# A change to a kernel

A Trainium2 kernel in raw Bass. Each change is traced through the code before it is run; then its result is given, and at the end why.

## The inputs

From the reference program:

~~~python
D_MODEL = 1024
BATCH = 1
SEQ = 512
DEPTH = 2
N_META = 16
NORM_EPS = 1e-6
SSM_D_INNER = 2 * D_MODEL
SSM_HEAD_DIM = 64
SSM_HEADS = SSM_D_INNER // SSM_HEAD_DIM
SSM_GROUPS = 4
SSM_HEADS_PER_GROUP = SSM_HEADS // SSM_GROUPS
SSM_STATE = 128
SSM_CONV = 4
SSM_CHUNK = 256
SSM_CONV_DIM = SSM_D_INNER + 2 * SSM_GROUPS * SSM_STATE
SSM_IN_DIM = SSM_D_INNER + SSM_CONV_DIM + SSM_HEADS
SB_HEAD_DIM = 64
SB_HEADS = D_MODEL // SB_HEAD_DIM
SB_WIDTH = SB_HEADS * SB_HEAD_DIM
SB_Q_BLOCK = 128
D_FF = 256 * ((8 * D_MODEL // 3 + 255) // 256)
FFN_CONV = 3
CHUNK = 64
LEFT_CHUNKS = 8
BAND = LEFT_CHUNKS + 1
ATTN_HEAD_DIM = 64
ATTN_HEADS = D_MODEL // ATTN_HEAD_DIM
MAX_REL = 256
DN_HEAD_DIM = 128
DN_HEADS = D_MODEL // DN_HEAD_DIM
DN_WIDTH = DN_HEADS * DN_HEAD_DIM
CONV_K = 4
D_FF_2 = 4 * D_MODEL
EPS = 1e-6
N_MIXERS = 2
N_ATTN_LAYERS = (DEPTH + 1) // 2
N_DN_LAYERS = DEPTH // 2
_drawn_inputs = setup_inputs
def setup_inputs(seed=0):
    out = dict(first_inputs(seed))
    for name, value in second_inputs(seed + 1).items():
        if name != "x":
            out[name + "_2"] = value
    return out
def setup_inputs(seed=0):
    import zlib
    import numpy as np
    out = dict(_drawn_inputs(seed))
    spreads = {}
    factors = {'kv_norm': 4.79,
     'sb_norm': 8.0,
     'ffn_norm': 2.884,
     'ffn_conv_b': 2.796,
     'attn_norm_2': 8.0,
     'attn_rel_bias_2': 4.111,
     'dn_norm_2': 3.619,
     'dn_head_norm_2': 6.276,
     'mlp_norm_2': 3.118,
     'final_norm_2': 2.872}
    for name, (base, spread) in spreads.items():
        noise = np.random.default_rng([zlib.crc32(name.encode()), seed]).standard_normal(out[name].shape)
        drawn = base * np.exp(spread * noise) if base else spread * noise
        out[name] = jnp.asarray(drawn.astype(out[name].dtype))
    for name, factor in factors.items():
        out[name] = (out[name] * factor).astype(out[name].dtype)
    return out
~~~

## The kernel

This version passes the check below. Parts that the changes do not touch are left out, as marked.

~~~python
from contextlib import ExitStack
import concourse.bass as bass
from concourse import mybir
F32 = mybir.dt.float32
F32R = mybir.dt.float32r
ACT = mybir.ActivationFunctionType
ALU = mybir.AluOpType
AX = mybir.AxisListType.X
P = 128
D = 1024
KT = D // P
META = 16
SEQ = 512
# ... lines 14 to 75 left out
def build_program(nc, slabs, params, x_in, rel_in, consts_in, out):
    ctx = ExitStack()
    with ctx:
        sems = {}
        def S(name):
            if name not in sems:
                sems[name] = ctx.enter_context(nc.semaphore(name))
            return sems[name]
# ... lines 84 to 104 left out
        mh, M0 = padded("mid_hi", KT, F32R)
        ml, M1 = padded("mid_lo", KT, F32R)
        X, X0 = place("mix_x", [P, 16, LA])
# ... lines 108 to 112 left out
        v_tmp, _ = padded("v_tmp", KT, at=M0)
        zd_t, _ = padded("zd_t", KT, at=M1)
# ... lines 115 to 134 left out
        ps = ctx.enter_context(nc.psum_tensor("ps", [P, 8, 512], F32))
# ... lines 136 to 146 left out
        def col(name, k=0, rows=slice(0, P)):
            return par[rows, PARAM_AT[name] + k:PARAM_AT[name] + k + 1]
# ... lines 149 to 162 left out
        def slab_hi(act, s, i=0):
            n = s + AHEAD
            act.wait_ge(S(f"w_loaded{n % RING}"), 16 * (n // RING + 1) + 16 * i)
            act.activation(w_high[:, n % RING, :], w_raw[:, n % RING, :], ACT.Copy).then_inc(S("w_hi"), 1)
        def slab_lo(dve, s, i=0):
            n = s + AHEAD
            dve.wait_ge(S("w_hi"), n + 1 + 4 * i)
            dve.tensor_tensor(w_low[:, n % RING, :], w_raw[:, n % RING, :],
                              w_high[:, n % RING, :].bitcast(F32), ALU.subtract).then_inc(S("w_lo"), 1)
        def lows_begin(eng, name):
            eng.wait_ge(S("w_lo"), SLAB0[name] + AHEAD)
# ... lines 174 to 176 left out
        def steps(eng, name, body, lastloop=False):
# ... lines 178 to 221 left out
        def blocks_pe(pe, s, bank, hi, lo, b0, b1, k0, start, stop, T=LA):
# ... lines 223 to 277 left out
        def split_lo(dve, xi, kt, gain, T, gk=0):
            dve.wait_ge(S("x_hi"), KT * xi + kt + 1)
            dve.scalar_tensor_tensor(xl[:, kt, 0:T], hv(kt, T), gain_col(gain, gk + kt),
                                     xh[:, kt, 0:T].bitcast(F32), ALU.mult, ALU.subtract).then_inc(S("x_lo"), 1)
# ... lines 282 to 304 left out
        def join_square(act, u):
# ... lines 306 to 308 left out
            act.activation(dst, hv(u, SEQ), ACT.Square, scale=col("final_norm", u)).then_inc(S("join_sq"), 1)
# ... lines 310 to 314 left out
        def residual_act(act, name, T, n=None, split=None, join=False, first=0):
            s0, kgs = SLAB0[name], KGS[name]
            for u in range(KT):
# ... lines 318 to 327 left out
                elif n == 9:
# ... lines 329 to 334 left out
                    act.activation(hv(u, T), hv(u, T), ACT.Copy, scale=col("final_norm_2", u)).then_inc(S("y_gain"), 1)
# ... lines 336 to 380 left out
        def ffn_dve(dve, layer, n, split):
# ... lines 382 to 385 left out
            for r, k in enumerate(FFN_ROUNDS):
# ... lines 387 to 390 left out
                def hid_lo(q, i):
                    dve.wait_ge(S("mid_hi"), mid0 + q + 1 + 2 * i)
                    dve.tensor_tensor(tile_of(ml, q + 2 * i, TD), t1[:, q, 0:TD], tile_of(mh, q + 2 * i, TD).bitcast(F32),
                                      ALU.subtract).then_inc(S("mid_lo"), 1)
# ... lines 395 to 415 left out
        def ffn_act(act, layer, n, n_next, split):
# ... lines 417 to 420 left out
            for r, k in enumerate(FFN_ROUNDS):
# ... lines 422 to 426 left out
                def body(j, i):
# ... lines 428 to 434 left out
                    else:
                        act.wait_ge(S("hidden"), g0 + q + 1 + 2 * i)
                        act.activation(tile_of(mh, q + 2 * i, TD), t1[:, q, 0:TD], ACT.Copy).then_inc(S("mid_hi"), 1)
# ... lines 438 to 445 left out
        def mlp_dve(dve, layer, n, split):
            stats_dve(dve, n)
            for r in range(MT // KT):
                name = f"mlp{layer}_up{r}"
                mid0, u0 = MID0[f"mlp{layer}"] + KT * r, 32 * layer + KT * r
                def hid_lo(j, i):
                    dve.wait_ge(S("mid_hi"), mid0 + j + 1 + 4 * i)
                    dve.wait_ge(S("squared"), u0 + j + 1 + 4 * i)
                    dve.tensor_tensor(ml[:, bass.ds(j + 4 * i, 1), 0:SEQ].rearrange("p a t -> p (a t)"),
                                      t2[:, j % 2, 0:SEQ],
                                      mh[:, bass.ds(j + 4 * i, 1), 0:SEQ].rearrange("p a t -> p (a t)").bitcast(F32),
                                      ALU.subtract).then_inc(S("mid_lo"), 1)
# ... lines 458 to 773 left out
        def ssd_act(act):
# ... lines 775 to 826 left out
            def group_hi(g, f):
                t = 4 * g + f
                act.wait_ge(S("hg_full"), t + 1)
                act.activation(hg_hi[:, t, :], X[:, t, :], ACT.Copy).then_inc(S("hg_hi"), 1)
            def take_prep(g, k):
# ... lines 832 to 842 left out
                act.activation(dst, src, ACT.Copy).then_inc(S("ssd_prep_taken"), 1)
            def square_y(g, f):
# ... lines 845 to 850 left out
                act.activation(sqb[:] if f else gsq[g % 2][:], X[:, t, :], ACT.Square).then_inc(S("ssd_gsq"), 1)
            for j in range(XT):
                if j:
                    slab_hi(act, Z0 + j)
                if j == 2:
                    act.preload_act_table_set("natural_log_exp_and_others")
                    softplus_act(act, sem, 0, dt_in[R2, :], col("ssd_dt_bias", 0, R2), row_e, row_l)
                    act.activation(nega[R2, :], col("ssd_a_log", 0, R2), ACT.Exp).then_inc(sem, 1)
                    for rows, k in ((R32, 0), (R_LO, SSM_HEADS), (R_NONE, 0)):
                        act.activation(pick_r[rows, :], ident[rows, k:k + SSM_HEADS], ACT.Copy)
                    act.activation(sel_r[:], ident, ACT.Copy).then_inc(S("ssd_split"), 1)
# ... lines 862 to 919 left out
        def ssd_dve(dve):
# ... lines 921 to 931 left out
            def step_size(first, last):
                softplus_dve(dve, sem, 0, S("ssd_softplus"), 3, dt_in[R2, :], col("ssd_dt_bias", 0, R2), row_e, row_l,
                             row_u, row_m, dt_rows[R2, :], first, last)
            def decay_rows():
# ... lines 936 to 948 left out
                dve.tensor_scalar(later_r[:], causal, 1.0, BIG, ALU.subtract, ALU.mult).then_inc(S("ssd_split"), 1)
# ... lines 950 to 1012 left out
            def add_into(p):
                dve.wait_ge(S("ssd_y_taken"), p + 1)
                dve.tensor_tensor(X[:, p, P:LA], X[:, p, P:LA], into[:, p % 2, :], ALU.add).then_inc(S("ssd_gated"), 1)
            def gate_y(p):
# ... lines 1017 to 1019 left out
                dve.tensor_tensor(X[:, p, :], X[:, p, :], z_t[:, p, :], ALU.mult).then_inc(S("ssd_gated"), 1)
# ... lines 1021 to 1025 left out
            def group_lo(g, f):
                t = 4 * g + f
                dve.wait_ge(S("hg_hi"), t + 1)
                dve.tensor_tensor(hg_lo[:, t, :], X[:, t, :], hg_hi[:, t, :].bitcast(F32),
                                  ALU.subtract).then_inc(S("hg_lo"), 1)
# ... lines 1031 to 1340 left out
        def sb_act(act):
            stats_act(act, 2, LA)
            for j in range(KT):
# ... lines 1344 to 1348 left out
                act.activation(mh[:, j, :], h[:, j, :], ACT.Copy, scale=col("sb_norm", j)).then_inc(S("x_hi"), 1)
# ... lines 1350 to 1388 left out
            def out_hi(p):
                act.wait_ge(S("sb_values"), p + 1)
                for bk, c, l0, m in O_PIECES:
                    op = act.activation(o_hi[:, p, l0:l0 + m], ps[:, o_bank(p) + bk, c:c + m], ACT.Copy)
                op.then_inc(S("sb_o_hi"), 1)
            act.activation(tri_r[:], neg_tri, ACT.Copy).then_inc(S("sb_tri"), 1)
# ... lines 1395 to 1416 left out
        def sb_dve(dve):
            stats_dve(dve, 2)
            for j in range(KT):
# ... lines 1420 to 1422 left out
                dve.scalar_tensor_tensor(ml[:, j, :], h[:, j, :], col("sb_norm", j), mh[:, j, :].bitcast(F32),
                                         ALU.mult, ALU.subtract).then_inc(S("x_lo"), 1)
# ... lines 1425 to 1454 left out
            def softplus_lo(hh, parts=range(3)):
                for k in parts:
# ... lines 1457 to 1459 left out
                    for high, o, e, part in SP_SPLIT:
                        if part == k:
                            op = dve.tensor_tensor(sp_lo[:, hh % 3, o:e], sp_t[:, hh % 3, o:e], high.bitcast(F32), ALU.subtract)
                    op.then_inc(S("sb_sp_lo"), 1)
            def out_lo(p):
                dve.wait_ge(S("sb_o_hi"), p + 1)
                for bk, c, l0, m in O_PIECES:
                    op = dve.tensor_tensor(o_lo[:, p, l0:l0 + m], ps[:, o_bank(p) + bk, c:c + m],
                                           o_hi[:, p, l0:l0 + m].bitcast(F32), ALU.subtract)
                op.then_inc(S("sb_o"), 1)
# ... lines 1470 to 1478 left out
            for rows in (sp_t[:, :, LOFF[4]:LPK], B[:, 4, :]):
                op = dve.memset(rows, 0.0)
# ... lines 1481 to 1493 left out
            for p in range(KT):
# ... lines 1495 to 1518 left out
                out_lo(p)
# ... lines 1520 to 1589 left out
        def join_state(dve, kt):
            dve.wait_ge(S("join_rstd"), 1)
            dve.wait_ge(S("x_lo"), 48)
            dve.scalar_tensor_tensor(hv(kt, SEQ), hv(kt, SEQ), col("final_norm", kt), rvar[:, 0:SEQ],
# ... lines 1594 to 1622 left out
        def rel_pe(pe):
# ... lines 1624 to 1638 left out
            def scores(hh):
# ... lines 1640 to 1646 left out
                def block(i):
# ... lines 1648 to 1650 left out
                    else:
                        q, k = X[own, f, P * i:P * i + P], X[own, 8 + f, 0:n]
# ... lines 1653 to 1684 left out
            def out_tile(r, u):
# ... lines 1686 to 1691 left out
                mm = blocks_pe(pe, s, out_bank(r, u), mh, ml, 4 * (u % 2), 4 * (u % 2) + 4, 4 * r, True, True, SEQ)
# ... lines 1693 to 1707 left out
            for hh in range(NH):
                if hh + 1 < NH:
                    scores(hh + 1)
                for k in range(3):
# ... lines 1712 to 1718 left out
                    elif k == 1:
# ... lines 1720 to 1723 left out
                        elif hh % 2:
# ... lines 1725 to 1728 left out
        def rel_act(act):
# ... lines 1730 to 1739 left out
            def take_t(hh):
# ... lines 1741 to 1743 left out
                act.activation(probT[:, hh % 2, 0:512], ps[:, 3, :], ACT.Copy).then_inc(S("rel_ta"), 1)
            def out_hi(p):
                act.wait_ge(S("rel_values"), p + 1)
                act.activation(mh[:, p, 0:SEQ], ps[:, O_BANK, :], ACT.Copy).then_inc(S("rel_o_hi"), 1)
            exps(0)
            for hh in range(NH):
# ... lines 1750 to 1756 left out
                if hh % 2 == 0 and hh:
                    out_hi(hh // 2 - 1)
                if hh == NH - 1:
                    out_hi(hh // 2)
# ... lines 1761 to 1765 left out
        def rel_dve(dve):
            slab_lo(dve, SR)
            join_dve(dve)
            def take_unit(n):
# ... lines 1770 to 1772 left out
                if kind == 0:
                    op = dve.tensor_tensor(X[:, 8 + f, 0:SEQ], src, rstd[:, 0:SEQ], ALU.mult)
                elif kind == 1:
                    op = dve.scalar_tensor_tensor(X[:, f, 0:SEQ], src, 0.125, rstd[:, 0:SEQ], ALU.mult, ALU.mult)
# ... lines 1777 to 1817 left out
            def out_lo(p):
                dve.wait_ge(S("rel_o_hi"), p + 1)
                dve.tensor_tensor(ml[:, p, 0:SEQ], ps[:, O_BANK, :], mh[:, p, 0:SEQ].bitcast(F32),
                                  ALU.subtract).then_inc(S("rel_o"), 1)
# ... lines 1822 to 1845 left out
            for hh in range(NH):
# ... lines 1847 to 1858 left out
                if hh % 2 == 0 and hh:
                    out_lo(hh // 2 - 1)
                if hh == NH - 1:
                    out_lo(hh // 2)
                elif hh % 2:
# ... lines 1864 to 1880 left out
        DH = 8
        CH = 4
        take = scratch("dn_", A0, A_SIZE)
        k_tok = take("k_tok", CH, D)
        big = [take(f"big{i}", CH, P) for i in range(8)]
        t1a = [sb(f"dn_t{i}", CH, P, at=at) for i, at in enumerate(
            [T1_AT, T1_AT + 2048, T2_AT, T2_AT + 2048, PAD_AT, PAD_AT + 2048, CACC_AT, CACC_AT + 2048])]
        take_c = scratch("dnc_", C0, C_SIZE)
        big += t1a + [take_c("c0", CH, P), take_c("c1", CH, P)]
# ... lines 1890 to 1893 left out
        gc_tok = take_b("gc_tok", CH, DH)
        be_tok = take_b("be_tok", CH, DH)
        nbe_tok = take_b("nbe_tok", CH, DH)
        glast = [take_b(f"glast{z}", CH) for z in range(2)]
        eglast = [take_b(f"eglast{z}", CH) for z in range(2)]
        kfac = [take_b(f"kfac{z}", CH) for z in range(2)]
        dneg = take_b("dneg", 1)
        KB, QG, BV, DM, LT, PM, XM, XTM, KD = range(9)
        buf = [big[0:9], big[9:18]]
        R8, RB = slice(0, DH), slice(32, 32 + DH)
        osq = [sqa, rstd]
# ... lines 1905 to 1913 left out
        def l2_square(act, u):
# ... lines 1915 to 1917 left out
            act.activation(l2_buf[u], X[:, l2_tile(u), 0:SEQ], ACT.Square).then_inc(S("l2_sq"), 1)
        row_buf = [zd_t[R8, 3 + k, 0:SEQ] for k in range(5)]
        ab_t, g_rows = sqb, rvar
        def kc(hh, c):
            return X[:, 8 + hh, P * c:P * c + P]
        HALF_P = P // 2
        DN_TOP, DN_LOW = slice(0, HALF_P), slice(HALF_P, P)
        DN_PARTS = 2
        DN_CP = CH // DN_PARTS
        DN_STEP = 2 // DN_PARTS
        def dn_packed(t, q, rows=slice(0, P)):
            return t[rows, DN_CP * q:DN_CP * q + DN_CP, 0:HALF_P]
        def dn_packed_bank(bank, q, rows=slice(0, P)):
            return ps[rows, bank, HALF_P * DN_CP * q:HALF_P * DN_CP * (q + 1)].rearrange("p (a b) -> p a b", b=HALF_P)
        def dn_turn_bank(b0, q):
            return b0 + (2 if DN_PARTS == 1 else 2 * q)
        dn_ident = levels[:, 6, 0:HALF_P]
        def dn_over_chunks(m):
            return m.rearrange("p (o n) -> p o n", o=1).to_broadcast((P, CH, HALF_P))
        def dn_pe(pe):
# ... lines 1938 to 1944 left out
            def after_z(j):
# ... lines 1946 to 1950 left out
                if 1 <= j <= 4:
# ... lines 1952 to 1955 left out
                    to_tokens(lambda f: v_tmp[:, f, :], j - 1, 1, 2)
                elif j == 5:
                    pe.wait_ge(S("vtok_taken"), 4)
                    pe.wait_ge(S("dn_scan"), CH)
                    pe.wait_ge(S("dn_softplus"), 5)
                    for c in range(CH):
                        pe.transpose(ps[:, 1, 8 * c:8 * c + 8], g_rows[R8, P * c:P * c + P], ident[R8, R8])
                    for c in range(CH):
                        mm = pe.transpose(ps[:, 3, 8 * c:8 * c + 8], ab_t[RB, P * c:P * c + P], ident[RB, RB])
                    mm.then_inc(S("dn_rows_t"), 1)
                elif j == 6:
                    pe.wait_ge(S("dn_tok"), 2)
                    pe.wait_ge(S("l2_done"), 8)
                    to_tokens(lambda f: X[:, 8 + f, :], 0, *K_BANKS[0])
                elif j == 7:
                    pe.wait_ge(S("l2_ln"), 16)
                    for i in (1, 3, 2):
                        if i == 3:
                            pe.wait_ge(S("k_tokens"), 1)
                        to_tokens(lambda f: X[:, 8 + f, :], i, *K_BANKS[i])
# ... lines 1976 to 1979 left out
            def out_sums(pr):
                for z in range(2):
                    pe.wait_ge(S("dn_osq"), 2 * pr + z + 1)
                    pe.wait_ge(S("dn_kb"), min(2 * pr + 2 + z + 1, DH))
                    pe.matmul(ps[:, 4 * z + 1, :], ones[:, 0:P], osq[z][:, 0:SEQ], start=True, stop=True)\
                      .then_inc(S("dn_osum"), 1)
            for pr in range(DH // 2):
                both = [(z, 2 * pr + z, 4 * z, buf[z]) for z in range(2)]
                for z, hh, b0, w in both:
                    if pr:
                        pe.wait_ge(S("dn_vnew"), 8 * (pr - 1) + 6 + z + 1)
                    elif z:
                        pe.wait_ge(S("vtok_taken"), 6)
                    pe.matmul(ps[:, b0, :], ident[R8, hh:hh + 1].to_broadcast((DH, P)), g_rows[R8, 0:SEQ],
                              start=True, stop=True)
                    pe.matmul(ps[:, b0 + 1, :], ident[RB, 32 + hh:33 + hh].to_broadcast((DH, P)), ab_t[RB, 0:SEQ],
                              start=True, stop=True).then_inc(S("dn_bc"), 1)
                for z, hh, b0, w in both:
                    pe.wait_ge(S("dn_kb"), hh + 1)
                    if pr:
                        pe.wait_ge(S("dn_oraw"), hh - 1)
                        pe.wait_ge(S("dn_state"), 6 * (pr - 1) + 4 + z + 1)
                    for c in range(CH):
                        pe.matmul(ps[:, b0 + 2, P * c:P * c + P], kc(hh, c), w[KB][:, c, :], start=True, stop=True)
                    for c in range(CH):
                        mm = pe.matmul(ps[:, b0 + 3, P * c:P * c + P], kc(hh, c), X[:, hh, P * c:P * c + P],
                                       start=True, stop=True)
                    mm.then_inc(S("dn_kk"), 1)
                def dn_turn(bank, c, a, parts=(DN_TOP, DN_LOW)):
                    for r in parts:
                        mm = pe.matmul(ps[r, bank, HALF_P * c:HALF_P * c + HALF_P], a[r, c, 0:HALF_P], ident[r, r],
                                       start=True, stop=True, skip_group_check=True)
                    return mm
                def dn_block(bank, c, a, b):
                    for r in (DN_TOP, DN_LOW):
                        mm = pe.matmul(ps[r, bank, HALF_P * c:HALF_P * c + HALF_P], a[r, c, 0:HALF_P], b[r, c, 0:HALF_P],
                                       start=True, stop=True, skip_group_check=True)
                    return mm
                for z, hh, b0, w in both:
                    pe.wait_ge(S("dn_l0"), hh + 1)
                    for c in range(CH):
# ... lines 2021 to 2024 left out
                for k in range(1, 6):
                    for z, hh, b0, w in both:
# ... lines 2027 to 2029 left out
                        for q in range(DN_PARTS):
                            pe.wait_ge(S("dn_xm"), 24 * pr + 4 * (k - 1) + 2 * z + DN_STEP * (q + 1))
                            for c in range(DN_CP * q, DN_CP * q + DN_CP):
                                mm = dn_block(b0 + 2 * q, c, w[KB], w[XM])
                            mm.then_inc(S("dn_pw"), DN_STEP)
                    for z, hh, b0, w in both:
# ... lines 2036 to 2041 stand in the diff
                            for c in range(DN_CP * q, DN_CP * q + DN_CP):
                                mm = dn_block(b0 + 1 + 2 * q, c, w[DM], w[XTM])
                            mm.then_inc(S("dn_px"), DN_STEP)
                    for z, hh, b0, w in both:
                        for q in range(DN_PARTS):
                            pe.wait_ge(S("dn_xt"), 28 * pr + 4 * k + 2 * z + DN_STEP * (q + 1))
                            for c in range(DN_CP * q, DN_CP * q + DN_CP):
                                mm = dn_turn(dn_turn_bank(b0, q), c, w[XTM], (DN_TOP, DN_LOW) if k < 5 else (DN_TOP,))
                            mm.then_inc(S("dn_pt"), DN_STEP)
                for z, hh, b0, w in both:
                    for q in range(DN_PARTS):
                        pe.wait_ge(S("dn_xm"), 24 * pr + 20 + 2 * z + DN_STEP * (q + 1))
                        for c in range(DN_CP * q, DN_CP * q + DN_CP):
                            mm = pe.matmul(ps[DN_LOW, b0 + 2 * q, HALF_P * c:HALF_P * c + HALF_P], w[LT][DN_TOP, c, HALF_P:P], w[XM][DN_TOP, c, 0:HALF_P],
                                           start=True, stop=True, skip_group_check=True)
                        mm.then_inc(S("dn_pw"), DN_STEP)
                for z, hh, b0, w in both:
                    for q in range(DN_PARTS):
                        pe.wait_ge(S("dn_w"), 24 * pr + 20 + 2 * z + DN_STEP * (q + 1))
                        pe.wait_ge(S("dn_low"), 4 * pr + 2 * z + DN_STEP * (q + 1))
                        for c in range(DN_CP * q, DN_CP * q + DN_CP):
                            mm = pe.matmul(ps[DN_TOP, b0 + 1 + 2 * q, HALF_P * c:HALF_P * c + HALF_P], w[DM][DN_LOW, c, 0:HALF_P], w[XTM][DN_LOW, c, DN_LOW],
                                           start=True, stop=True, skip_group_check=True)
                        mm.then_inc(S("dn_px"), DN_STEP)
                for c in range(CH):
                    if c:
                        for z, hh, b0, w in both:
# ... lines 2069 to 2074 stand in the diff
                            pe.wait_ge(S("dn_resid"), 6 * pr + 2 * (c - 1) + z + 1)
# ... lines 2076 to 2082 stand in the diff
                        pe.wait_ge(S("dn_vnew"), 8 * pr + 2 * c + z + 1)
                        pe.matmul(ps[:, b0 + 3, 0:P], w[KD][:, c, :], vnew[z][:], start=True, stop=True).then_inc(S("dn_sp"), 1)
                    for z, hh, b0, w in both:
                        pe.wait_ge(S("dn_vnew"), 8 * pr + 2 * c + z + 1)
                        mm = pe.matmul(ps[:, b0 + 2, P * c:P * c + P], vnew[z][:], w[PM][:, c, :], start=c == 0, stop=True)
                        if c == CH - 1:
                            mm.then_inc(S("dn_sp"), 1)
            out_sums(DH // 2 - 1)
            pe.wait_ge(S("dn_oln"), DH)
            pe.wait_ge(S("dn_o"), 1)
            gemm(pe, "dn_out", mh, ml, SEQ, ready=(S("dn_o"), 0))
        def dn_act(act):
# ... lines 2095 to 2097 left out
            conv_stage_act(act, "dn_qk", 24, None, CONV0["dn_in"], SEQ, lambda k: tile_of(X, k, SEQ))
            def values_body(j):
# ... lines 2100 to 2103 left out
                act.activation(v_tmp[:, j, 0:SEQ], cacc[:, j % 2, 0:SEQ], ACT.Silu).then_inc(S("conv_used"), 1)
# ... lines 2105 to 2114 left out
            for j in range(KT):
                if j:
                    slab_hi(act, SLAB0["dn_z"] + j)
                if j == 0:
                    act.preload_act_table_set("natural_log_exp_and_others")
                    softplus_act(act, sem, 0, ab_t[R8, 0:SEQ], col("dn_dt_bias_2", 0, R8), row_buf[0], row_buf[1])
                    act.activation(dneg[R8, :], col("dn_a_log_2", 0, R8), ACT.Exp).then_inc(sem, 1)
                    act.activation(ab_t[RB, 0:SEQ], ab_t[RB, 0:SEQ], ACT.Sigmoid).then_inc(sem, 1)
                elif j in (2, 3, 5, 6):
# ... lines 2124 to 2129 left out
            def z_gates():
                for j in range(KT):
                    act.wait_ge(S("tile_taken"), taken("dn_z", j, 0))
                    act.activation(zd_t[:, j, 0:SEQ], zd_t[:, j, 0:SEQ], ACT.Silu).then_inc(S("dn_z_silu"), 1)
                act.preload_act_table_set("natural_log_exp_and_others")
            act.wait_ge(S("slab_done"), SLAB0["dn_out"])
            for i, n in ((0, 5), (3, 7)):
                act.wait_ge(S("vtok_ready"), n)
                act.activation(k_tok[:, i, 0:SEQ], ps[:, K_BANKS[i][0], :], ACT.Copy)
                act.activation(k_tok[:, i, SEQ:2 * SEQ], ps[:, K_BANKS[i][0] + K_BANKS[i][1], :], ACT.Copy)\
                   .then_inc(S("k_tokens"), 1)
            def out_squares(pr):
                for z in range(2):
                    act.wait_ge(S("dn_sp"), 8 * pr + 6 + z + 1)
                    act.activation(osq[z][:, 0:SEQ], ps[:, 4 * z + 2, :], ACT.Square).then_inc(S("dn_osq"), 1)
            def out_factors(pr):
                for z in range(2):
                    act.wait_ge(S("dn_osum"), 2 * pr + z + 1)
                    act.activation(osq[z][:, 0:SEQ], ps[:, 4 * z + 1, :], ACT.Ln, scale=1.0 / P,
                                   bias=eps_col[:]).then_inc(S("dn_oln"), 1)
                for z in range(2):
                    act.wait_ge(S("dn_oln"), 2 * pr + z + 1)
                    act.activation(osq[z][:, 0:SEQ], osq[z][:, 0:SEQ], ACT.Exp, scale=-0.5).then_inc(S("dn_ors"), 1)
            def out_hi(pr):
                for z in range(2):
                    hh = 2 * pr + z
                    act.wait_ge(S("dn_ofull"), 2 * hh + 2)
                    act.activation(mh[:, hh, 0:SEQ], zd_t[:, hh, 0:SEQ], ACT.Copy).then_inc(S("dn_o_hi"), 1)
            for pr in range(DH // 2):
                both = [(z, 2 * pr + z, 4 * z, buf[z]) for z in range(2)]
                for z, hh, b0, w in both:
                    act.wait_ge(S("dn_bc"), hh + 1)
                    for c in range(CH):
                        op = act.activation(w[DM][:, c, :], ps[:, b0, P * c:P * c + P], ACT.Relu, scale=-1.0,
# ... lines 2164 to 2166 left out
                    act.activation(w[DM][:], w[DM][:], ACT.Exp, scale=-1.0).then_inc(S("dn_edm"), 1)
                for z, hh, b0, w in both:
                    act.activation(w[QG][:].rearrange("p a b -> p (a b)"), ps[:, b0, :], ACT.Exp).then_inc(S("dn_egc"), 1)
                    act.activation(glast[z][:], ps[:, b0, P - 1:SEQ:P], ACT.Copy).then_inc(S("dn_glast"), 1)
                    act.wait_ge(S("dn_glast"), hh + 1)
                    for c in range(CH):
                        act.activation(kfac[z][:, c:c + 1], gc_tok[:, c, hh:hh + 1], ACT.Exp, scale=-1.0,
                                       bias=glast[z][:, c:c + 1])
                    if pr:
                        act.wait_ge(S("dn_state"), 6 * (pr - 1) + 4 + z + 1)
                    act.activation(eglast[z][:], glast[z][:], ACT.Exp).then_inc(S("dn_kf"), 1)
                if pr:
# ... lines 2179 to 2190 stand in the diff
                        for c in range(CH):
                            op = act.activation(buf[z][BV][:, c, :], B[:, c, P * (2 * pr + z):P * (2 * pr + z) + P], ACT.Copy,
# ... lines 2193 to 2200 stand in the diff
                            op = act.activation(buf[z][KD][:, c, :], k_tok[:, c, P * (2 * pr + z):P * (2 * pr + z) + P], ACT.Copy,
                                                scale=kfac[z][:, c:c + 1])
# ... lines 2203 to 2212 stand in the diff
            dve.tensor_copy(levels[DN_LOW, 0:6, DN_TOP], levels[DN_LOW, 0:6, DN_LOW]).then_inc(S("levels_loaded"), 1)
            for r in (DN_TOP, DN_LOW):
                dve.tensor_copy(dn_ident[r, :], ident[r, r]).then_inc(S("levels_loaded"), 1)
            dve.memset(pad[:, :, 0:3], 0.0)
# ... lines 2217 to 2223 left out
            def decay_rows():
                softplus_dve(dve, sem, 0, S("dn_softplus"), 3, ab_t[R8, 0:SEQ], col("dn_dt_bias_2", 0, R8), *row_buf)
# ... lines 2226 to 2230 left out
                for c in range(CH):
                    dve.tensor_tensor_scan(g_rows[R8, P * c:P * c + P], ones[R8, 0:P], row_buf[3][:, P * c:P * c + P], 0.0,
                                           ALU.mult, ALU.add).then_inc(S("dn_scan"), 1)
            def l2_apply(g):
                for u in range(4 * g, 4 * g + 4):
                    t = l2_tile(u)
                    dve.wait_ge(S("l2_r"), u + 1)
                    dve.scalar_tensor_tensor(X[:, t, 0:SEQ], X[:, t, 0:SEQ], P ** -0.5 if t < 8 else 1.0,
# ... lines 2239 to 2244 left out
            for j in range(KT):
                take_scaled(dve, "dn_z", j, 0, zd_t[:, j, 0:SEQ], SEQ)
# ... lines 2247 to 2261 left out
                elif j == 6:
                    l2_apply(2)
                    l2_apply(3)
            dve.wait_ge(S("dn_softplus"), 6)
            dve.wait_ge(S("dn_tok"), 2)
            dve.scalar_tensor_tensor(nbe_tok[:].rearrange("p a b -> p (a b)"), nbe_tok[:].rearrange("p a b -> p (a b)"),
# ... lines 2268 to 2292 stand in the diff
                def first_update(z, hh, b0, w):
                    dve.wait_ge(S("dn_l0"), hh + 1)
                    dve.tensor_tensor(w[XTM][:, :, DN_TOP], dn_over_chunks(dn_ident), w[KB][:, :, DN_TOP], ALU.subtract)\
                       .then_inc(S("dn_xt"), 2)
                def untransposed(z, hh, b0, w):
                    dve.wait_ge(S("dn_pw"), 28 * pr + 2 * z + 2)
                    dve.tensor_tensor(w[XM][:, :, DN_TOP], dn_over_chunks(dn_ident),
                                      ps[:, b0 + 2, 0:HALF_P * CH].rearrange("p (a b) -> p a b", b=HALF_P), ALU.subtract)\
                       .then_inc(S("dn_xm"), 2)
                for z, hh, b0, w in both:
                    dve.wait_ge(S("dn_kk"), hh + 1)
                    dve.wait_ge(S("dn_mask"), hh + 1)
                    kk = ps[:, b0 + 2, :].rearrange("p (a b) -> p a b", a=CH)
                    dve.tensor_tensor(w[LT][DN_TOP, :, :], kk[DN_TOP, :, :], w[DM][DN_TOP, :, :], ALU.mult).then_inc(S("dn_lt"), 1)
                    dve.tensor_tensor(w[LT][DN_LOW, :, DN_TOP], kk[DN_LOW, :, DN_LOW], w[DM][DN_LOW, :, DN_LOW], ALU.mult).then_inc(S("dn_lt"), 1)
                    if z:
                        untransposed(*both[0])
                    dve.wait_ge(S("dn_lt"), 2 * hh + 2)
                    dve.tensor_tensor(w[KB][:, :, DN_TOP], w[LT][:, :, DN_TOP], dn_over_chunks(levels[:, 0, DN_TOP]), ALU.mult)\
# ... lines 2312 to 2326 stand in the diff
                                rows = slice(0, P) if k < 5 else DN_TOP
                                v = dn_packed(w[XTM], q, rows)
                                op = dve.tensor_tensor(v, v, dn_packed_bank(b0 + 1 + 2 * q, q, rows), ALU.subtract)
                            else:
                                op = dve.tensor_scalar(w[XTM][DN_TOP, DN_CP * q:DN_CP * q + DN_CP, DN_LOW], dn_packed_bank(b0 + 1 + 2 * q, q, DN_TOP),
                                                       -1.0, None, ALU.mult)
                            op.then_inc(S("dn_xt"), DN_STEP)
                    for z, hh, b0, w in both if k < 6 else ():
                        for q in range(DN_PARTS):
                            dve.wait_ge(S("dn_pt"), 20 * pr + 4 * (k - 1) + 2 * z + DN_STEP * (q + 1))
                            rows = slice(0, P) if k < 5 else DN_TOP
                            dve.tensor_copy(dn_packed(w[XM], q, rows), dn_packed_bank(dn_turn_bank(b0, q), q, rows))\
                               .then_inc(S("dn_xm"), DN_STEP)
                    for z, hh, b0, w in both if k == 5 else ():
# ... lines 2341 to 2353 stand in the diff
                            dve.wait_ge(S("dn_ks"), 6 * pr + 2 * (c - 1) + z + 1)
                            dve.scalar_tensor_tensor(resid[z][:], ps[:, b0, 0:P], nbe_tok[:, c, hh:hh + 1], w[BV][:, c, :],
                                                     ALU.mult, ALU.add).then_inc(S("dn_resid"), 1)
                    for z, hh, b0, w in both:
                        dve.wait_ge(S("dn_vp"), 8 * pr + 2 * c + z + 1)
                        dve.tensor_copy(vnew[z][:], ps[:, b0 + 1, 0:P]).then_inc(S("dn_vnew"), 1)
                    for z, hh, b0, w in both if c < CH - 1 else ():
                        dve.wait_ge(S("dn_sp"), 8 * pr + 2 * c + z + 1)
                        if c:
                            dve.wait_ge(S("dn_state"), 6 * pr + 2 * (c - 1) + z + 1)
                            op = dve.scalar_tensor_tensor(state[z][:], state[z][:], eglast[z][:, c:c + 1], ps[:, b0 + 3, 0:P],
                                                          ALU.mult, ALU.add)
# ... lines 2366 to 2377 stand in the diff
            lows_begin(pool, "dn_v")
            for j in range(2):
                slab_lo(pool, SLAB0["dn_v"] + j)
            for j in range(2, KT):
# ... lines 2382 to 2384 left out
            for u in range(N_EARLY, 16):
                if u >= NL2:
                    pool.wait_ge(S("l2_done"), u - NL2 + 1)
                pool.tensor_tensor(l2_buf[u % NL2], X[:, l2_tile(u), 0:SEQ], X[:, l2_tile(u), 0:SEQ], ALU.mult)\
                    .then_inc(S("l2_sq"), 1)
            pool.wait_ge(S("levels_loaded"), 19)
            for pr in range(DH // 2):
                both = [(z, 2 * pr + z, 4 * z, buf[z]) for z in range(2)]
                for z, hh, b0, w in both:
                    pool.wait_ge(S("dn_edm"), hh + 1)
                    pool.affine_select(out=w[DM][:], in_=w[DM][:], compare_op=ALU.is_ge, fill=0.0, base=0,
                                       pattern=[[0, CH], [1, P]], channel_multiplier=-1).then_inc(S("dn_mask"), 1)
                for k in range(1, 6):
                    for z, hh, b0, w in both:
                        pool.wait_ge(S("dn_pw"), 28 * pr + 4 * (k - 1) + 2 * z + 2)
                        if k == 1:
                            pool.wait_ge(S("dn_xt"), 28 * pr + 2 * z + 2)
                        pool.tensor_tensor(w[KB][:, :, DN_TOP], w[LT][:, :, DN_TOP], dn_over_chunks(levels[:, k, DN_TOP]), ALU.mult)\
                            .then_inc(S("dn_lk"), 1)
# ... lines 2404 to 2409 stand in the diff
                lows_pool(e, f"ffn{layer}_up0")
                stats_pool(e, n_next, SEQ if layer else LA)
            def tensor(e):
                ffn_pe(e, layer, n, xi)
# ... lines 2414 to 2423 left out
        def finish(eng, tiles, sem):
            eng.wait_ge(S("rstd_ready"), stat_no(9) + 1)
            eng.wait_ge(S("y_gain"), KT)
            for kt in tiles:
                eng.tensor_tensor(hv(kt, SEQ), hv(kt, SEQ), rstd[:, 0:SEQ], ALU.mult).then_inc(sem, 1)
# ... lines 2429 to 2443 left out
        def _(sp):
# ... lines 2445 to 2465 left out
            def swap_sb(f):
# ... lines 2467 to 2469 left out
                swap_halves(k_swap(f), X[:, f, P:3 * P].rearrange("p (a n) -> p a n", a=2), S("swapped"))
                swap_halves(q_swap[:], X[:, 8 + f, P:LA], S("swapped"))
            def swap_rel(f):
# ... lines 2473 to 2475 left out
                swap_halves(rel_k[:], X[:, 8 + f, 0:3 * P], S("swapped"))
                swap_halves(rel_q[:], X[:, f, P:3 * P], S("swapped"))
# ... lines 2478 to 2547 left out
def host_arrays(np, a):
# ... lines 2549 to 2555 left out
        at = 0
# ... lines 2557 to 2580 left out
    values = {
# ... lines 2582 to 2591 left out
        "dn_head_norm_2": column(np, a["dn_head_norm_2"][0]), "mlp_norm_2": tiles_of(a["mlp_norm_2"].reshape(-1)),
# ... lines 2593 to 2601 left out
    one = np.ones((P, P))
# ... lines 2603 to 2621 left out
~~~

## The check

Each version is built for the chip and then run in the instruction-level simulator with its race detector on. The run must end, and the outputs must be finite and agree with the reference within bounds. A version can fail by a data race, a semaphore race, a deadlock, NaN or inf, wrong values, a read of memory that it has not written, or a refusal by the build. The simulator fills memory that was never written with NaN and refuses most reads of bytes that still belong to an earlier tile.

## Change 1, to the kernel above

~~~diff
--- before.py
+++ after.py
@@ -2036,6 +2036,12 @@
                         if k == 1:
                             if pr:
                                 pe.wait_ge(S("dn_oln"), 2 * pr - 2 + z + 1)
+                            pe.wait_ge(S("dn_w"), 24 * pr + 2 * z + 2)
+                            for c in range(CH):
+                                mm = dn_block(b0 + 1, c, w[KD], w[XTM])
+                            mm.then_inc(S("dn_px"), 2)
+                            continue
+                        if k == 2:
                             pe.wait_ge(S("dn_pm"), hh + 1)
                         for q in range(DN_PARTS):
                             pe.wait_ge(S("dn_w"), 24 * pr + 4 * (k - 1) + 2 * z + DN_STEP * (q + 1))
@@ -2069,6 +2075,8 @@
                             pe.wait_ge(S("dn_state"), 6 * pr + 2 * (c - 1) + z + 1)
                             pe.matmul(ps[:, b0, 0:P], kc(hh, c), state[z][:], start=True, stop=True).then_inc(S("dn_ks"), 1)
                         for z, hh, b0, w in both:
+                            if c == 1:
+                                pe.wait_ge(S("dn_corner"), 4 * pr + 2 + z + 1)
                             pe.matmul(ps[:, b0 + 2, P * c:P * c + P], state[z][:], w[QG][:, c, :], start=True, stop=False)
                     for z, hh, b0, w in both:
                         if c:
@@ -2076,7 +2084,7 @@
                         else:
                             pe.wait_ge(S("dn_xt"), 28 * pr + 24 + 2 * z + 2)
                             pe.wait_ge(S("dn_prep"), hh + 1)
-                            pe.wait_ge(S("dn_corner"), hh + 1)
+                            pe.wait_ge(S("dn_corner"), 4 * pr + z + 1)
                         src = resid[z][:] if c else w[BV][:, 0, :]
                         pe.matmul(ps[:, b0 + 1, 0:P], w[XTM][:, c, :], src, start=True, stop=True).then_inc(S("dn_vp"), 1)
                     for z, hh, b0, w in both if c < CH - 1 else ():
@@ -2179,12 +2187,13 @@
                     out_factors(pr - 1)
                 for k in range(1, 7):
                     for z, hh, b0, w in both:
-                        if k == 1:
+                        if k == 2:
                             act.wait_ge(S("dn_pm"), hh + 1)
                         rows = DN_LOW if k == 6 else slice(0, P)
+                        copied = w[KD] if k == 1 else w[DM]
                         for q in range(DN_PARTS):
                             act.wait_ge(S("dn_pw"), 28 * pr + 4 * k + 2 * z + DN_STEP * (q + 1))
-                            act.activation(dn_packed(w[DM], q, rows), dn_packed_bank(b0 + 2 * q, q, rows), ACT.Copy)\
+                            act.activation(dn_packed(copied, q, rows), dn_packed_bank(b0 + 2 * q, q, rows), ACT.Copy)\
                                .then_inc(S("dn_w"), DN_STEP)
                     z = k % 2
                     if k in (2, 3):
@@ -2193,8 +2202,6 @@
                                                 scale=be_tok[:, c, 2 * pr + z:2 * pr + z + 1])
                         op.then_inc(S("dn_bv"), 1)
                     elif k in (4, 5):
-                        if k == 5 and pr:
-                            out_hi(pr - 1)
                         act.wait_ge(S("k_tokens"), 2)
                         act.wait_ge(S("vtok_taken"), 6)
                         for c in range(CH):
@@ -2203,10 +2210,25 @@
                         op.then_inc(S("dn_prep"), 1)
                 if pr == 0:
                     z_gates()
+                else:
+                    out_hi(pr - 1)
                 out_squares(pr)
             out_factors(DH // 2 - 1)
             out_hi(DH // 2 - 1)
             residual_act(act, "dn_out", SEQ, 8, (8, "mlp_norm_2", KT))
+        def norm_out(eng, hh):
+            o, g = v_tmp[:, hh, 0:SEQ], zd_t[:, hh, 0:SEQ]
+            eng.wait_ge(S("dn_ors"), hh + 1)
+            eng.wait_ge(S("dn_oraw"), hh + 1)
+            eng.tensor_tensor(o, o, osq[hh % 2][:, 0:SEQ], ALU.mult).then_inc(S("dn_ofull"), 1)
+            eng.wait_ge(S("dn_ofull"), 2 * hh + 1)
+            if hh == 0:
+                eng.wait_ge(S("dn_z_silu"), 8)
+            eng.tensor_tensor(g, o, g, ALU.mult).then_inc(S("dn_ofull"), 1)
+        def out_lo(eng, hh):
+            eng.wait_ge(S("dn_o_hi"), hh + 1)
+            eng.tensor_tensor(ml[:, hh, 0:SEQ], zd_t[:, hh, 0:SEQ], mh[:, hh, 0:SEQ].bitcast(F32),
+                              ALU.subtract).then_inc(S("dn_o"), 1)
         def dn_dve(dve):
             stats_dve(dve, 7)
             dve.wait_ge(S("levels_loaded"), 16)
@@ -2268,25 +2290,15 @@
                                      -1.0, be_tok[:].rearrange("p a b -> p (a b)"), ALU.mult, ALU.mult)\
                .then_inc(S("dn_nbe"), 1)
             dve.wait_ge(S("dn_nbe"), 1)
-            def norm_out(hh):
-                o, g = v_tmp[:, hh, 0:SEQ], zd_t[:, hh, 0:SEQ]
-                dve.wait_ge(S("dn_ors"), hh + 1)
-                dve.wait_ge(S("dn_oraw"), hh + 1)
-                dve.scalar_tensor_tensor(o, o, col("dn_head_norm_2"), osq[hh % 2][:, 0:SEQ],
-                                         ALU.mult, ALU.mult).then_inc(S("dn_ofull"), 1)
-                dve.wait_ge(S("dn_ofull"), 2 * hh + 1)
-                if hh == 0:
-                    dve.wait_ge(S("dn_z_silu"), 8)
-                dve.tensor_tensor(g, o, g, ALU.mult).then_inc(S("dn_ofull"), 1)
-            def out_lo(pr):
-                for z in range(2):
-                    hh = 2 * pr + z
-                    dve.wait_ge(S("dn_o_hi"), hh + 1)
-                    dve.tensor_tensor(ml[:, hh, 0:SEQ], zd_t[:, hh, 0:SEQ], mh[:, hh, 0:SEQ].bitcast(F32),
-                                      ALU.subtract).then_inc(S("dn_o"), 1)
+            def keep_out(z, hh):
+                dve.wait_ge(S("dn_osq"), hh + 1)
+                dve.tensor_scalar(v_tmp[:, hh, 0:SEQ], ps[:, 4 * z + 2, :], col("dn_head_norm_2"), None, ALU.mult)\
+                   .then_inc(S("dn_oraw"), 1)
             for pr in range(DH // 2):
                 both = [(z, 2 * pr + z, 4 * z, buf[z]) for z in range(2)]
                 for z, hh, b0, w in both:
+                    if pr:
+                        keep_out(z, hh - 2)
                     dve.wait_ge(S("dn_bc"), hh + 1)
                     dve.tensor_tensor(w[KB][:].rearrange("p a b -> p (a b)"), X[:, 8 + hh, 0:SEQ], ps[:, b0 + 1, :],
                                       ALU.mult).then_inc(S("dn_kb"), 1)
@@ -2312,15 +2324,20 @@
                        .then_inc(S("dn_l0"), 1)
                     first_update(z, hh, b0, w)
                 untransposed(*both[1])
-                for z, hh, b0, w in both:
+                def within_chunks(z, hh, b0, w):
                     dve.tensor_tensor(w[PM][:], ps[:, b0 + 3, :].rearrange("p (a b) -> p a b", a=CH), w[DM][:],
                                       ALU.mult).then_inc(S("dn_pm"), 1)
-                def queries(z, hh, b0, w):
-                    dve.wait_ge(S("dn_egc"), hh + 1)
-                    q = w[QG][:].rearrange("p a b -> p (a b)")
-                    dve.tensor_tensor(q, q, X[:, hh, 0:SEQ], ALU.mult)
+                def second_update(z, hh, b0, w):
+                    dve.wait_ge(S("dn_px"), 24 * pr + 2 * z + 2)
+                    dve.tensor_tensor(w[XTM][:, :, DN_TOP], w[XTM][:, :, DN_TOP],
+                                      ps[:, b0 + 1, 0:HALF_P * CH].rearrange("p (a b) -> p a b", b=HALF_P), ALU.subtract)\
+                       .then_inc(S("dn_xt"), 2)
+                within_chunks(*both[0])
+                second_update(*both[0])
+                second_update(*both[1])
+                within_chunks(*both[1])
                 for k in range(1, 7):
-                    for z, hh, b0, w in both:
+                    for z, hh, b0, w in both if k > 1 else ():
                         for q in range(DN_PARTS):
                             dve.wait_ge(S("dn_px"), 24 * pr + 4 * (k - 1) + 2 * z + DN_STEP * (q + 1))
                             if k < 6:
@@ -2341,13 +2358,6 @@
                         for q in range(DN_PARTS):
                             dve.tensor_tensor(w[XTM][DN_LOW, DN_CP * q:DN_CP * q + DN_CP, DN_LOW], dn_packed(w[XTM], q, DN_LOW),
                                               dn_packed_bank(b0 + 1 + 2 * q, q, DN_LOW), ALU.subtract).then_inc(S("dn_low"), DN_STEP)
-                    if k == 1:
-                        queries(*both[0])
-                        queries(*both[1])
-                    elif k in (3, 4) and pr:
-                        norm_out(2 * pr - 5 + k)
-                    elif k == 5 and pr:
-                        out_lo(pr - 1)
                 for c in range(CH):
                     if c:
                         for z, hh, b0, w in both:
@@ -2366,12 +2376,14 @@
                         else:
                             op = dve.tensor_copy(state[z][:], ps[:, b0 + 3, 0:P])
                         op.then_inc(S("dn_state"), 1)
-                for z, hh, b0, w in both:
-                    dve.wait_ge(S("dn_osq"), hh + 1)
-                    dve.tensor_copy(v_tmp[:, hh, 0:SEQ], ps[:, b0 + 2, :]).then_inc(S("dn_oraw"), 1)
-            norm_out(DH - 2)
-            norm_out(DH - 1)
-            out_lo(DH // 2 - 1)
+            for z in range(2):
+                keep_out(z, DH - 2 + z)
+            dve.wait_ge(S("dn_ofull"), 2 * DH - 4)
+            dve.wait_ge(S("dn_o"), DH - 2)
+            for z in range(2):
+                norm_out(dve, DH - 2 + z)
+            for z in range(2):
+                out_lo(dve, DH - 2 + z)
             residual_dve(dve, "dn_out", SEQ, (8, "mlp_norm_2", KT))
         def dn_pool(pool):
             lows_pool(pool, "dn_qk")
@@ -2404,6 +2416,16 @@
                 for z, hh, b0, w in both:
                     pool.wait_ge(S("dn_low"), 4 * pr + 2 * z + 2)
                     pool.memset(w[XTM][DN_LOW, :, DN_TOP], 0.0).then_inc(S("dn_corner"), 1)
+                pool.wait_ge(S("dn_corner"), 4 * pr + 2)
+                for z, hh, b0, w in both:
+                    pool.wait_ge(S("dn_egc"), hh + 1)
+                    q = w[QG][:, 1:CH, :].rearrange("p a b -> p (a b)")
+                    pool.tensor_tensor(q, q, X[:, hh, P:SEQ], ALU.mult).then_inc(S("dn_corner"), 1)
+                if pr:
+                    for z in range(2):
+                        norm_out(pool, 2 * pr - 2 + z)
+                    for z in range(2):
+                        out_lo(pool, 2 * pr - 2 + z)
             stats_pool(pool, 8, SEQ)
         def ffn_parts(layer, n, xi, n_next, split):
             def pool(e):
~~~

### Trace

**Step 1. The hunks, in order.**
- PE, k == 1: `dn_block(b0 + 1, c, w[KD], w[XTM])` over four chunks, `dn_px` +2, then `continue`. The `dn_pm` wait moves to k == 2.
- PE, chunk loop: a `dn_corner` wait of 4*pr+2+z+1 at c == 1. The older wait becomes 4*pr+z+1.
- ACT: the k == 1 power is copied to `w[KD]`. The `dn_pm` wait moves to k == 2.
- ACT: `out_hi(pr - 1)` moves from k == 5 to before `out_squares(pr)`.
- `norm_out` and `out_lo` now take an engine, and the gain leaves `norm_out`.
- DVE: `keep_out` multiplies bank 4z+2 by `dn_head_norm_2` into `v_tmp`, at the start of the next pair.
- DVE: `queries` goes; `within_chunks` and `second_update` come; the k == 1 update leaves the loop.
- DVE: the in-loop `norm_out` and `out_lo` go; a tail handles heads 6 and 7.
- Pool: query products for chunks 1..3, then `norm_out` and `out_lo` of the previous pair.

**Step 2. Do the counts of the first Newton step agree?** DN_PARTS=2, DN_CP=2, DN_STEP=1. For pair 0, ACT k=1 raises `dn_w` to 2 (z=0) and 4 (z=1); PE waits 24*pr+2*z+2, that is 2 and 4. `dn_px` becomes 2, then 4. `second_update` waits the same 2 and 4. `dn_xt` is 4 after both `first_update` calls, then 6 and 8. The PE turn at k=1 waits 28*pr+4+2z+(q+1): 5, 6 and 7, 8. At k=2 DVE waits `dn_px` 5..8, and PE increments four more there. Per pair `dn_px` totals 4*5+4=24 and `dn_xt` 4+24=28, so pair 3 starts at 72 and 84 as its waits expect.

**Step 3. PSUM around that step.** The new product writes bank b0+1, columns 64c..64c+63, thus 0..255. `second_update` reads exactly 0:256 as four blocks. Who used bank b0+1 before? DVE read the beta broadcast for `dn_kb`, and PE passed `dn_kb` before the Gram products. For pr > 0, `ones` sums sit there, and PE waits `dn_oln` 2*pr-2+z+1, which ACT posts after its Ln reads the bank. Bank b0+3 still holds the key-query product, read by `within_chunks`. PE first overwrites it at k=2, q=1, behind `pe.wait_ge(S("dn_pm"), hh + 1)`. The k=2 write of b0+1 follows the k=1 turn, which waited for `dn_xt` from the reader. No two engines meet in a bank.

**Step 4. Is KD free at k=1?** `buf[0][KD]` is `big[8]`, the first T1 tile, and `buf[1][KD]` is `big[17]`, c1. In a later pair KD's last reader is the `dn_sp` matmul at c=2. ACT's k=1 copy waits `dn_pw` of a later matmul; the Trainium skill's TensorE page states that MATMULs complete in program order, so that reader has finished. ACT later overwrites KD at k=4 (z=0) and k=5 (z=1). It waits `dn_pw` of k=4 or 5 first, issued after the k=1 product. In pair 0, T1 and C memory could have older users. The k=1 `dn_pw` hangs on DVE's `dn_l0`, issued after `l2_apply(3)`, so DVE's preparatory work lies behind it. The remaining C scratch is in unprinted lines. Written and read bytes match: chunks 0..3, columns 0:64, all rows.

**Step 5. DM and XTM.** `within_chunks` reads the masked `w[DM]`; ACT now overwrites it first at k=2, after `dn_pm`. Nothing reads DM at k=1. `second_update` reads XTM that DVE itself wrote. The chain is `dn_xt` 28*pr+2z+2, Pool's k=1 `dn_lk`, the power product, `dn_w`, `dn_px`, then DVE; the PE line that would wait `dn_lk` is unprinted. Pool's wait also precedes its overwrite of KB. DVE overwrites XTM only after `dn_px`, so PE's read is over. The k=1 copies into XM still run because that loop is conditioned on k < 6.

**Step 6. Query factors.** Formerly DVE multiplied all four chunks. Is chunk 0 needed? QG is read only under `if c:`, so c=1..3; slice `1:CH` is 384 elements, matching `X[:, hh, P:SEQ]`. Pool waits `dn_egc` for ACT's exponentials. `dn_corner` in pair 0 runs 1, 2 for memsets and, after Pool waits for 2, 3 and 4 for products. PE at c=0 waits 1, 2; at c=1 waits 3, 4. In pair 3 these are 13, 14 and 15, 16. The next ACT write of QG follows `dn_bc`, issued after PE consumed these products. With `queries` went DVE's wait on `dn_egc`; DVE touches QG nowhere else in the printed lines. That wait stood after the k=1 products and could not have guarded their write to bank b0.

**Step 7. Delayed output copy.** In pair 1, `keep_out(0, 0)` waits `dn_osq` 1 and `keep_out(1, 1)` waits 2. Each reads its bank after ACT's square. PE may reuse bank b0+2 only past `dn_oraw` hh-1: 1 for head 2, 2 for head 3. Before that it writes only banks b0 and b0+1. The gain is a per-partition factor; applying it before the rstd factor gives the same product, and squares still come from ungained PSUM. A DVE PSUM input, SBUF column scalar and SBUF output are legal.

**Step 8. Pool norm and the osq buffers.** Pair 1 on Pool: norm heads 0 and 1 wait `dn_ors` and `dn_oraw` 1, 2; `dn_ofull` goes 1..4, with waits 1 and 3 between dependent operations. Head 0 also waits for all eight z gates. Could ACT overwrite `osq` while Pool reads? `out_hi(0)` waits `dn_ofull` 2 and 4 before `out_squares(1)`, so both reads are over. `v_tmp` shares mh's start M0, and zd_t shares M1. ACT writes `mh[hh]` after `dn_ofull` 2hh+2, and `out_lo` replaces `zd_t[hh]` after `dn_o_hi`. Pool operands are all SBUF, so its lack of PSUM access is respected.

**Step 9. Cycles?** Pool's `out_lo` waits ACT's `out_hi`, which waits Pool's `norm_out`; both norms are issued first. ACT reaches `out_hi` after k=6, whose Pool inputs precede the blocked point. Of Pool's signals, PE's chunk loop needs only `dn_corner`, posted before the norms. Pair 2's `dn_mask` on Pool waits for pair 1's `out_hi(0)`, itself independent of pair 2. DVE's `keep_out` needs `out_squares` of the finished pair, reachable by the same argument.

**Step 10. The tail and sharing of counters.** Pool handles heads 0..5, giving `dn_ofull` 12 and `dn_o` 6. DVE waits exactly 12 and 6 before its increments, so the two engines' contributions cannot mix. Head 6 gives 13, 14; head 7 gives 15, 16; ACT's last `out_hi` waits 14 and 16. `dn_o` ends at 8. Final `out_sums` needs `dn_osq` 7 and 8, independent of these tail norms. DVE issues both `keep_out` calls first.

**Step 11. Weighing.** No reached fault appears. The riskiest access is the early use of KD; it is closed between pairs by the `dn_pw` wait behind in-order matmuls, and before the refill by the k=4/5 waits. The osq reuse is closed by `out_hi(pr - 1)` before `out_squares(pr)`. Some uncertainty remains over unprinted scratch aliases and PE waits. The forecast is that it passes.

Verdict before the run: it passes the check (chance of passing: 83 in 100).

### Result

The version passed the check. It also gave the right result on a Trainium2 chip.

## Why change 1 passed

A near version failed with a data race:

~~~text
RaceCondition: Serialization hazard (Pool instruction with Q7 core 0 writing SBUF partitions 64-79 then Pool instruction with Q7 core 4 writing SBUF partitions 64-79): the earlier instruction is Pool instruction #470 and engine Pool is only synchronized with Pool instructions through #468 when the current instruction issues; two Q7 cores both reading, or both writing, the same 16 SBUF partitions at the same time can corrupt data and hang the Pool engine (seen on trn2 hardware). Make the Pool engine wait for the earlier instruction's completion before it issues the current one.
Earlier instruction:
[cut]
~~~

From that version to this one:

~~~diff
--- before.py
+++ after.py
@@ -2417,4 +2417,5 @@
                     pool.wait_ge(S("dn_low"), 4 * pr + 2 * z + 2)
                     pool.memset(w[XTM][DN_LOW, :, DN_TOP], 0.0).then_inc(S("dn_corner"), 1)
+                pool.wait_ge(S("dn_corner"), 4 * pr + 2)
                 for z, hh, b0, w in both:
                     pool.wait_ge(S("dn_egc"), hh + 1)
~~~

The weakest place is Pool's step from the corner memsets to the query products. `pool.memset(w[XTM][DN_LOW, :, DN_TOP], 0.0)` starts at partition 64, so Q7 core 0 serves partitions 64-79. `pool.tensor_tensor(q, q, X[:, hh, P:SEQ], ALU.mult)` starts at partition 0, so core 4 serves the same 64-79. The buffers differ, but two cores writing the same 16 partitions at once is the hazard. The rule comes from the message. The Trainium skill's GPSIMD page adds that consecutive Pool instructions are no barrier between cores.

`pool.wait_ge(S("dn_corner"), 4 * pr + 2)` closes it. Each pair adds four increments, two from memsets and two from products; the wait therefore asks for 2, 6, 10 and 14, which are met only when both memsets of that pair have completed.

The near version lacked just this line. Its products waited only for `dn_egc`, which ACT posts and which says nothing about Pool's memsets. The message names the cores and partitions, with Pool synchronized through #468 and the earlier instruction #470. That #470 is a corner memset, and the later one a query product, is likely; the text is cut before it names them.

The chip gave the right result with the wait; the near version on a chip is not run.

The trace in hindsight. The forecast was right, but the trace never raised the risk that the near version exposes. Step 6 reads the deciding wait only as counting: "after Pool waits for 2, 3 and 4 for products". It does not ask which Q7 cores serve a start at partition 64 against a start at 0. Step 11 calls the early use of KD the riskiest access instead. Step 4 rested on unprinted older users of the C scratch, and step 5 on an unprinted PE wait for `dn_lk`. The clean run with its race detector settles both doubts for the simulator.

To carry over. When a change puts a Pool instruction starting at one partition directly behind a Pool instruction starting at another, map each Q7 core to its partitions, and require a wait on the earlier one's completion wherever different cores serve the same 16 partitions, even if the buffers differ.
